# A change to a kernel

A Trainium2 kernel in raw Bass. Each change is traced through the code before it is run; then its result is given, and at the end why.

## The inputs

From the reference program:

~~~python
D_MODEL = 1024
BATCH = 1
SEQ = 512
DEPTH = 1
SSM_HEADS = 16
SSM_HEAD_DIM = 64
SSM_WIDTH = SSM_HEADS * SSM_HEAD_DIM
SSM_GROUPS = 2
SSM_STATE = 128
CONV_WIDTH = 4
CHUNK = 128
CONV_DIM = SSM_WIDTH + 2 * SSM_GROUPS * SSM_STATE
ATT_HEADS = 16
ATT_HEAD_DIM = 64
ATT_WIDTH = ATT_HEADS * ATT_HEAD_DIM
Q_BLOCK = 128
MIX_WIDTH = SSM_WIDTH + ATT_WIDTH
D_FF = 4 * D_MODEL
SPLITS = [SSM_WIDTH,
          SSM_WIDTH + CONV_DIM,
          SSM_WIDTH + CONV_DIM + SSM_HEADS,
          SSM_WIDTH + CONV_DIM + SSM_HEADS + ATT_WIDTH,
          SSM_WIDTH + CONV_DIM + SSM_HEADS + 2 * ATT_WIDTH,
          SSM_WIDTH + CONV_DIM + SSM_HEADS + 3 * ATT_WIDTH]
IN_COLS = SPLITS[-1] + ATT_HEADS
DEEPNORM_ALPHA = (2.0 * DEPTH) ** 0.25
DEEPNORM_BETA = (8.0 * DEPTH) ** -0.25
LN_EPS = 1e-5
RMS_EPS = 1e-5
CHUNK_2 = 64
N_PREV_CHUNKS = 8
BAND = N_PREV_CHUNKS + 1
D_MIX = D_MODEL
HEAD_DIM = 64
ATTN_WIDTH = D_MIX // 2
N_ATTN_HEADS = ATTN_WIDTH // HEAD_DIM
CONV_K = 3
def setup_inputs(seed=0):
    out = dict(first_inputs(seed))
    for name, value in second_inputs(seed + 1).items():
        if name != "x":
            out[name + "_2"] = value
    return out
def setup_inputs(seed=0):
    import zlib
    import numpy as np
    out = dict(_drawn_inputs(seed))
    spreads = {}
    factors = {'b_ada': 2.808,
     'conv_b': 8.0,
     'ssm_norm_w': 2.728,
     'ln1_b': 4.015,
     'ln2_b': 4.179,
     'q_norm_g_2': 8.0,
     'k_norm_g_2': 8.0,
     'rel_bias_2': 8.0}
    for name, (base, spread) in spreads.items():
        noise = np.random.default_rng([zlib.crc32(name.encode()), seed]).standard_normal(out[name].shape)
        drawn = base * np.exp(spread * noise) if base else spread * noise
        out[name] = __import__('jax').numpy.asarray(drawn.astype(out[name].dtype))
    for name, factor in factors.items():
        out[name] = (out[name] * factor).astype(out[name].dtype)
    return out
~~~

## The kernel

This version passes the check below. Parts that the changes do not touch are left out, as marked.

~~~python
from contextlib import ExitStack
import numpy as np
import concourse.bass as bass
from concourse import mybir
F32 = mybir.dt.float32
F32R = mybir.dt.float32r
ALU = mybir.AluOpType
ACT = mybir.ActivationFunctionType
AX = mybir.AxisListType.X
P = 128
S = 512
D = 1024
TB = S // P
KT = D // P
SSM_W, SSM_H, HD, ST = 1024, 16, 64, 128
# ... lines 16 to 34 left out
U_XBC = 1
# ... lines 36 to 40 left out
U_WO1 = U_QK1 + 6
U_WO2 = U_WO1 + 4
# ... lines 43 to 45 left out
U_CP = U_QKV2 + 6
U_WO3 = U_CP + 4
U_FF2 = U_WO3 + 4
UNITS = U_FF2 + 8 * QUARTERS
N_ADA, ADA_EARLY = 24, 8
N_LATE = N_ADA - ADA_EARLY
N_XBC = (1, 0)
N_V = (4, 0)
N_WO2 = (5, 1)
# ... lines 55 to 60 left out
P_WO3 = P_FF1 + 2 * QUARTERS + 3
P_FF2 = P_WO3 + 2
T_H, T_SSM, T_ATT, T_X1 = 0, 8, 16, 24
# ... lines 64 to 74 stand in the diff
XS_ORDER = (8, 9, 0, 2, 4, 6, 1, 3, 5, 7)
SSM_BANKS = (0, 1, 2, 3, 4, 5, 0, 1)
ADA_COL = 256
# ... lines 78 to 87 left out
LATE_FIRST = 6
LATE_STEP = (1, 2, 3, 5, 6, 7, 9, 10, 11, 13)
class Link:
    def __init__(self, eng, sem):
        self.eng, self.sem, self.n, self.extra = eng, sem, 0, 0
    def __call__(self, ins):
        self.n += 1
        ins.then_inc(self.sem, 1)
# ... lines 96 to 101 left out
def build(nc, x, c, w_ada, b_ada, w_in, conv_w, conv_b, dt_bias, a_log, d_skip, ssm_norm_w, f_bias,
# ... lines 103 to 105 left out
    with ExitStack() as ctx:
        def sb(name, shape, dt=F32):
            return ctx.enter_context(nc.sbuf_tensor(name, shape, dt))
        def sem(name):
            return ctx.enter_context(nc.semaphore(name))
        bank = [ctx.enter_context(nc.psum_tensor(f"bank{b}", [P, 512], F32)) for b in range(8)]
# ... lines 112 to 117 left out
        a_hi, a_lo = [None] * 2, [None] * 2
        for n in (1, 0):
            a_hi[n], a_lo[n] = sb(f"a_hi{n}", [P, KT, S], F32R), sb(f"a_lo{n}", [P, KT, S], F32R)
        tmp = sb("tmp", [P, 2, S])
# ... lines 122 to 128 left out
        def view(at, *dims):
            n = int(np.prod(dims))
            v = arena[:, at:at + n]
            if len(dims) == 2:
                v = v.rearrange("p (a b) -> p a b", a=dims[0])
            elif len(dims) == 3:
                v = v.rearrange("p (a b c) -> p a b c", a=dims[0], b=dims[1])
            return v
        xtok = view(18432, TB, D)
        ada = view(0, 4, KT, 512)
        xbc = view(4096, CT, S)
        dtf = view(19456, 6, S)
        xs = view(10240, TB, D)
        btok = view(18432, TB, 2, ST)
        xc = view(19456, 1024)
        xd = view(20480, 1024)
        prev = view(21504, 1024)
        cbm = view(16384, 4, 2 * P)
        ada_late = [[view(18432 + 2048 * n, 2048) for n in range(2)], [view(10240 + 2048 * n, 2048) for n in range(2)]]
# ... lines 148 to 154 stand in the diff
        x1 = view(14336, TB, D)
        row = view(18432, 4, D)
        rl = view(0, 2, S)
        qkv2 = view(4096, 3, TB, 512)
        sq2 = view(0, TB, 512)
        qkT2 = view(10240, 2, 4, S)
        cp = view(18432, 8, S)
        relt = view(2048, 2, H2, P)
# ... lines 163 to 169 stand in the diff
        keep = masks[:, 0]
        hide = masks[:, 1]
        poolw = masks
        ones = sb("ones", [P, P])
        vec_in = view(16384, 2, P)
        c_rows = view(16640, P)
        dt_raw = view(16768, KT, DT_W)
# ... lines 177 to 181 left out
        dta = tmp[:, 0].rearrange("p (a b) -> p a b", a=8)
        ex2 = sb("ex", [P, 2, 3, SSM_H])
        st = sb("st", [P, 16])
        head_rs = sb("head_rs", [P, 64])
        st2 = sb("st2", [P, 64])
        stat = sb("stat", [P, 8, 6])
        mv = sb("mv", [P, TB, 2])
        nhalf = sb("nhalf", [P, 64])
# ... lines 190 to 195 stand in the diff
        V_ATT, V_N1, V_N2, V_CW2, V_PS, V_QG, V_KG, V_C = 0, 8, 16, 24, 30, 32, 33, 34
        V_LN = (42, 58)
        mxs, rsum, rinv = sb("mxs", [P, 2, 4]), sb("rsum", [P, 2, 4]), sb("rinv", [P, 2, 4])
        landed = [sem("landed0"), sem("landed1")]
        dt_hi_made, dt_made, x0_lo = sem("dt_hi_made"), sem("dt_made"), sem("x0_lo")
        w_hi_made, w_lo_made, ticks = sem("w_hi_made"), sem("w_lo_made"), sem("ticks")
# ... lines 202 to 204 left out
        tile_made, a_hi_made, a_lo_made = sem("tile_made"), sem("a_hi_made"), sem("a_lo_made")
# ... lines 206 to 213 left out
        late_sum, col_mm, late_made = sem("late_sum"), sem("col_mm"), sem("late_made")
# ... lines 215 to 221 left out
        ex_in, ex_made, xc_made, xd_made = sem("ex_in"), sem("ex_made"), sem("xc_made"), sem("xd_made")
        y_mm, st_mm, prev_made, y_made = sem("y_mm"), sem("st_mm"), sem("prev_made"), sem("y_made")
        y_sq, rs_made = sem("y_sq"), sem("rs_made")
# ... lines 225 to 230 stand in the diff
        cp_read, rrow_mm, rrow_made, r2_made, xhat_made = sem("cp_read"), sem("rrow_mm"), sem("rrow_made"), sem("r2_made"), sem("xhat_made")
        ln_shift, xhat_last = sem("ln_shift"), sem("xhat_last")
        ln_var, ln_rs, ln_made, sum_made = sem("ln_var"), sem("ln_rs"), sem("ln_made"), sem("sum_made")
# ... lines 234 to 253 left out
        def late_place(n):
            at_ = 256 * (n % 2)
            return tmp[:, n // 2 % 2, at_:at_ + 256]
        def late_slot(n):
            return ada_late[n >= LATE_FIRST][n % 2]
# ... lines 259 to 265 left out
            return k_split[:, min(p, 1), half], k_split[:, min(p, 1), 2 + half]
        def own(half):
# ... lines 268 to 273 stand in the diff
        @block.sync
        def _(sp):
            def load(i, per, u0, src, k, split=True):
                if split and not (isinstance(i, int) and i * per + u0 < 3):
                    sp.wait_ge(w_lo_made, at(i, per, u0 - 1))
                sp.dma_start(raw[:, u0 % 2].rearrange("p (k n) -> p k n", k=k), src).then_inc(landed[u0 % 2], 16)
            def columns(i, per, u0, w, col, split=True):
                load(i, per, u0, w[:, :, bass.ds(col, 256)], 8, split)
# ... lines 282 to 286 left out
            def late_ada(n):
                if n < 2:
                    sp.wait_ge(y_mm, 4)
                else:
                    sp.wait_ge(late_sum, n - 1)
                if n in (LATE_FIRST, LATE_FIRST + 1):
                    sp.wait_ge(y_sq, 4)
                    sp.wait_ge(turned, R_SSM + 8)
                col = 256 * (ADA_EARLY + n)
                sp.dma_start(late_slot(n).rearrange("p (k n) -> p k n", k=8), w_ada_v[:, :, col:col + 256])\
                    .then_inc(late_in[n % 2], 16)
# ... lines 298 to 377 left out
        def _(pool):
# ... lines 379 to 480 left out
            pool.tensor_tensor(dt_lo, dt_raw, dt_hi.bitcast(F32), ALU.subtract).then_inc(dt_made, 1)
            for part in range(4):
# ... lines 483 to 485 left out
                ins = pool.tensor_tensor(w_lo[:, U_XBC % 2, cols], raw[:, U_XBC % 2, cols], w_hi[:, U_XBC % 2, cols].bitcast(F32), ALU.subtract)
                ins.then_inc(x0_lo if part < 2 else w_lo_made, 1)
# ... lines 488 to 494 left out
            for u in range(U_QK, U_V + 4):
                lo(u)
                if u == U_V:
                    pool.wait_ge(cum_out, 32)
# ... lines 499 to 510 stand in the diff
            lo(U_WO2 + 1)
            rms_root(1, RMS_EPS)
            lo(U_WO2 + 2)
            load_row(1, ln1_g)
            load_row(2, ln1_b)
            pool_weights()
            lo(U_WO2 + 3)
            lo(U_WO2 + 4)
# ... lines 519 to 550 left out
        def _(act):
            link = Link(act, act_link)
            def hi(u0, i=0, per=0, late=0):
                act.wait_ge(landed[u0 % 2], at(i, 8 * per, 16 * (u0 // 2 + u0 % 2 + pairs_loaded(u0))))
                if not (isinstance(i, int) and i * per + u0 < 3):
                    act.wait_ge(ticks, at(i, 2 * per, 2 * u0 - 2 + late))
                act.activation(w_hi[:, u0 % 2], raw[:, u0 % 2], ACT.Copy).then_inc(w_hi_made, 1)
            def turned_hi(r0, buf, k, b, scale, bias=None):
                act.wait_ge(turned, r0 + k + 1)
                if bias is None:
                    act.activation(a_hi[buf][:, k], bank[b][:], ACT.Copy, scale=scale).then_inc(a_hi_made, 1)
                else:
                    act.activation(a_hi[buf][:, k], bank[b][:], ACT.Identity, scale=scale, bias=bias).then_inc(a_hi_made, 1)
            def normalize(turn, t):
                act.wait_ge(ln_shift, 3 * turn + t + 1)
                act.activation(x1[:, t], x1[:, t], ACT.Identity, scale=st[:, 8 + t:9 + t], bias=st2[:, 4 + t:5 + t]).then_inc(xhat_made, 1)
            def turned_affine(r0, t0, buf, scale, bias):
                def rest(k):
                    act.wait_ge(a_hi_made, t0 + k + 1)
                    if t0 + k >= 2:
                        act.wait_ge(a_lo_made, t0 + k - 1)
                    act.activation(tmp[:, k % 2], a_hi[buf][:, k].bitcast(F32), ACT.Identity, scale=-1.0, bias=bias(k)).then_inc(tile_made, 1)
# ... lines 573 to 577 left out
            def read_rows(u0, s, dst, scale=None):
                for t in range(TB):
                    act.wait_ge(ticks, 2 * u0 + 3 + t // 2)
                    act.activation(dst(t), bank[4 * s + t][:], ACT.Copy, scale=scale(t) if scale else 1.0).then_inc(evac[s], 1)
            def squares(turn, src, junk, after, n):
                for t in range(TB):
                    act.wait_ge(after, n(t))
                    act.activation(junk, src[:, t], ACT.Square, accum_out=st[:, t:t + 1]).then_inc(y_sq, 1)
# ... lines 586 to 597 stand in the diff
                for m, (b, n) in enumerate(zip(PT_BANKS[h // 16], (4, 4, 2))):
                    act.wait_ge(pt_t, 3 * h + m + 1)
                    act.activation(dst[:, 512 * m:512 * m + n * P], bank[b][:, 0:n * P], ACT.Copy).then_inc(pt_made, 1)
            def feed_forward(u0, m0, n0, i, units):
                for b in range(2):
                    for j in range(4):
                        if j == 2:
                            hi(u0 + 2 * b + 2, i, 8)
                        elif b and j == 0:
                            hi(u0 + 3, i, 8)
                        k = 4 * b + j
                        act.wait_ge(ticks, at(i, 16, 2 * (u0 + 2 * b) + j + 1))
# ... lines 610 to 612 left out
                        act.activation(a_hi[1][:, k], rl[:, k % 2], ACT.Square).then_inc(a_hi_made, 1)
                for b in range(5, units):
                    hi(u0 + b, i, 8)
            def small_vectors():
                act.wait_ge(cleared, 2)
                for at_, src, n, side in ((V_BADA, b_ada, 48, 0), (V_CONVB, conv_b, CT, 0),
# ... lines 619 to 622 left out
                    act.dma_start(vec_in[at_:at_ + n, side, :], src.rearrange("a (k p) -> (a k) p", k=n)).then_inc(vecs_in, 16)
# ... lines 624 to 632 left out
            def g_row(turn, b, place):
                for half in range(2):
                    act.wait_ge(g_mm, 2 * turn + half + 1)
                    act.activation(row[:, place, 512 * half:512 * half + 512], bank[b + half][:], ACT.Copy).then_inc(g_made, 1)
# ... lines 637 to 649 left out
            def copy_xs(m):
                b = XS_ORDER[m]
                act.wait_ge(xs_t, m + 1)
                dst = xs[:, b // 2, 512 * (b % 2):512 * (b % 2) + 512] if b < 8 else \
# ... lines 654 to 710 left out
            def split_hi(n, b):
                pair = n // 2
# ... lines 713 to 738 left out
            def read_v(d):
                act.wait_ge(ticks, 2 * U_V + 2 * d + 2)
                for n in range(2):
                    act.activation(vtok[:, 2 * (d - 2) + n, 512:1024], bank[V_BANKS[d - 2][n]][:], ACT.Copy).then_inc(evac[1], 1)
            read_v(2)
            def wo1_tile(n):
                act.wait_ge(ticks, 2 * U_WO1 + 2 * (n // 2) + 2)
                if n == 0:
                    act.wait_ge(rs_made, 1)
                    act.wait_ge(late_sum, N_LATE)
                t, half = n % 4, n // 4
                act.activation(yacc[:, t, 512 * half:512 * half + 512], bank[n % 2][:], ACT.Copy,
                               scale=st[:, 4 + t:5 + t]).then_inc(yacc_read, 1)
# ... lines 752 to 754 left out
            for s in range(18):
                if s == 2:
                    read_v(3)
                elif 3 <= s < 15:
                    split_hi(s + 1, (s - 1) % 2)
                elif s == 16:
                    wo1_tile(0)
                    wo1_tile(1)
                if s == 1:
                    hi(U_QK1, late=1)
# ... lines 765 to 770 stand in the diff
                if s % 2 == 0 and 2 <= s < 14:
# ... lines 772 to 796 stand in the diff
            for t in range(TB - 1):
                normalize(0, t)
            hi(U_FF1 + 1)
            turned_affine(R_X1, T_X1, 0, lambda k: mod[:, 48 + k:49 + k], lambda k: mod[:, 56 + k:57 + k])
# ... lines 801 to 817 left out
            act.activation(tmp[:, 1], bank[4][:], ACT.Copy).then_inc(rrow_made, 1)
            hi(U_CP + 1)
            act.wait_ge(rel_flip, 1)
            for n in range(2):
                for half in range(2):
                    act.activation(relt[:, 1 - n, 4 * half:4 * half + 4].rearrange("p s k -> p (s k)"), bank[REL_BANKS[n][half]][:], ACT.Copy)\
                        .then_inc(bias_made, 1)
            hi(U_CP + 2)
            for n, band in enumerate((band_q, band_k)):
                act.wait_ge(q2_made, 4 * n + 4)
                for half in range(2):
                    act.dma_start(band[other(half)], qkT2[own(half), n]).then_inc(band_in[n], 16)
# ... lines 830 to 837 stand in the diff
                        b, o = SB[q]
                        return bank[b][:, o:o + (q + 1) * P]
                    probabilities(16 + s - 1, score, prob2[:, (s - 1) % 2])
                if s in (2, 3):
                    mix_hi(s - 2)
                elif s in (6, 7):
# ... lines 844 to 852 stand in the diff
                if k == 4:
                    hi(U_FF2 + 1)
                turned_hi(R_N3, 0, k, N3_BANKS[k], v1[:, V_N2 + k:V_N2 + k + 1])
            squares(3, x1, junk, evac[0], lambda t: 4 * (N_WO3[0] + 1))
# ... lines 857 to 860 left out
        def _(dve):
            link = Link(dve, dve_link)
            def tile_lo(t0, m0, buf, k, i=0, per=0):
                dve.wait_ge(a_hi_made, at(i, per, t0 + 1))
                dve.tensor_tensor(a_lo[buf][:, k], tmp[:, m0 % 2], a_hi[buf][:, k].bitcast(F32), ALU.subtract)\
                    .then_inc(a_lo_made, 1)
            def tmp_free(t0, i=0, per=0):
                if not (isinstance(i, int) and i * per + t0 < 2):
                    dve.wait_ge(a_lo_made, at(i, per, t0 - 1))
            def split_affine(m0, buf, scale):
                for k in range(KT):
                    dve.wait_ge(tile_made, m0 + k + 1)
                    dve.scalar_tensor_tensor(a_lo[buf][:, k], bank[k][:], scale(k), tmp[:, k % 2], ALU.mult, ALU.add).then_inc(a_lo_made, 1)
            def split_turned(t0, buf, scale, banks, k0=0):
                for k in range(len(banks)):
                    dve.wait_ge(a_hi_made, t0 + k + 1)
                    dve.scalar_tensor_tensor(a_lo[buf][:, k0 + k], bank[banks[k]][:], scale(k), a_hi[buf][:, k0 + k].bitcast(F32),
                                             ALU.mult, ALU.subtract).then_inc(a_lo_made, 1)
            def maxima(h, src):
                if h:
                    dve.wait_ge(mx_made, h)
                for q in range(TB):
                    ins = dve.reduce_max(rinv[:, 0, q:q + 1], src(q), AX)
                link(ins)
# ... lines 885 to 898 stand in the diff
                    link(ins)
                    link(dve.bn_aggr(mv[:, t], stat[:, 2 * t:2 * t + 2].rearrange("p a b -> p (a b)")))
                    dve.tensor_scalar(mv[:, t, 1:2], mv[:, t, 1:2], LN_EPS, None, ALU.add).then_inc(ln_var, 1)
            def shift(turn, t):
                dve.wait_ge(ln_rs, 4 * turn + t + 1)
                dve.scalar_tensor_tensor(st2[:, 4 + t:5 + t], mv[:, t, 0:1], -1.0, st[:, 8 + t:9 + t], ALU.mult, ALU.mult).then_inc(ln_shift, 1)
            def normalize_last(turn):
                t = TB - 1
                dve.wait_ge(ln_rs, 4 * turn + TB)
                for half in range(2):
                    part = x1[:, t, 512 * half:512 * half + 512]
                    dve.tensor_scalar(part, part, mv[:, t, 0:1], st[:, 8 + t:9 + t], ALU.subtract, ALU.mult).then_inc(xhat_last, 1)
            def gain(turn):
                dve.wait_ge(turned, (R_X1, R_N2)[turn] + 8)
                dve.wait_ge(rows_in, 32 * turn + 32)
                for t in range(TB):
                    link(dve.tensor_tensor(x1[:, t], x1[:, t], row[:, 1], ALU.mult))
                    dve.tensor_tensor(x1[:, t], x1[:, t], row[:, 2], ALU.add).then_inc(ln_made, 1)
            def wait_row(u0, p0, t, i=0, u_per=0, p_per=0):
                if t % 2 == 0:
                    dve.wait_ge(even_done, at(i, 2 * p_per, 2 * p0 + t // 2 + 1))
                else:
                    dve.wait_ge(ticks, at(i, 2 * u_per, 2 * u0 + 3 + t // 2))
            def feed_forward(u0, t0, m0, n0, p0, i, add):
                for b in range(2):
                    for j in range(4):
# ... lines 925 to 927 left out
                        dve.tensor_tensor(tmp[:, k % 2], rl[:, k % 2], rl[:, k % 2], ALU.mult).then_inc(tile_made, 1)
                        dve.wait_ge(tile_made, at(i, 8, m0 + k + 1))
                        tile_lo(t0 + k, m0 + k, 1, k, i, 8)
                for b in range(2):
                    for t in range(TB):
# ... lines 933 to 953 stand in the diff
                dve.wait_ge(vecs_t, 1)
                dve.tensor_copy(vec[:].rearrange("p a b -> p (a b)"), bank[7][:, 0:256]).then_inc(vecs_made, 1)
                dve.wait_ge(vecs_made, 1)
                for n in range(1, 4):
                    before = [(ada_in[n], 16)] + ([(col_mm, n - 1)] if n >= 2 else [])
                    weigh(tmp[:, n % 2], lambda k: ada[:, n, k], before, ada_sum)
                dve.wait_ge(col_mm, 4)
                dve.tensor_tensor(mod[:, 0:8], bank[7][:, 256:264], v0[:, V_BADA:V_BADA + 8], ALU.add)
                dve.scalar_tensor_tensor(mod[:, 8:16], bank[7][:, 264:272], 1.0, v0[:, V_BADA + 8:V_BADA + 16], ALU.add, ALU.add).then_inc(mod_made, 1)
# ... lines 963 to 967 left out
            def late_mod():
# ... lines 969 to 974 left out
                dve.tensor_tensor(mod[:, 56:64], mod[:, 56:64], mod[:, 24:32], ALU.add).then_inc(late_made, 1)
# ... lines 976 to 1008 left out
            def convolve(n):
                q = XBC_ORDER[n]
                dve.wait_ge(tap_made, n + 1)
                for lag in (1, 2, 3):
                    w = V_CONVW + (3 - lag) * CT + q
                    ins = dve.scalar_tensor_tensor(xbc[:, q, lag:], bank[XBC_BANK[n % 4]][:, 0:S - lag], v0[:, w:w + 1],
# ... lines 1015 to 1033 left out
            def ssd():
# ... lines 1035 to 1056 left out
                for ch in range(TB):
# ... lines 1058 to 1065 left out
                    if ch:
                        for g in range(2):
                            part = slice(512 * g, 512 * g + 512)
                            d = e[:, 0, 8 * g:8 * g + 8].unsqueeze(2).broadcast_to([P, 8, HD])
                            ins = dve.tensor_tensor(by_head(off[:, part]), by_head(bank[2 + g][:]), d, ALU.mult)
# ... lines 1071 to 1090 left out
            def split_lo(n, b):
                for half in range(2):
                    rows_ = own(half)
# ... lines 1094 to 1131 left out
            def pooling(n):
                for n in (n,):
                    u = cp[:, 6 + n]
                    src, at_ = u, 0
                    for lag in (1, 2) if n == 0 else (1, 2, 4, 8):
                        dst = cp[:, at_]
                        link(dve.tensor_copy(dst[:, 0:lag], src[:, 0:lag]))
                        link(dve.tensor_tensor(dst[:, lag:], src[:, lag:], src[:, 0:S - lag], ALU.add))
                        src, at_ = dst, 1 - at_
                    for po, place, w in ((0, at_, 2 if n == 0 else 8), (64, 1 - at_, 4 if n == 0 else 16)):
# ... lines 1142 to 1144 left out
                        ins = dve.scalar_tensor_tensor(u[h, 16:], cp[h, place, 16:], 1.0 / w, u[h, 16:], ALU.mult, ALU.subtract)
# ... lines 1146 to 1168 left out
            dve.wait_ge(a_lo_made, T_H + 8)
# ... lines 1170 to 1180 left out
            for half in range(2):
                split_turned(T_SSM + 4 * half, 1, lambda k: v0[:, V_SSM + 4 * half + k:V_SSM + 4 * half + k + 1],
                             SSM_BANKS[4 * half:4 * half + 4], 4 * half)
                split_lo(2 + half, 6 + half)
            for n in range(LATE_FIRST):
                late_ada(n)
            for s in range(18):
                if 1 <= s < 17:
# ... lines 1189 to 1202 stand in the diff
                ins = dve.tensor_tensor(yacc[:, t], yacc[:, t], row[:, 0], ALU.mult)
            link(ins)
            dve.wait_ge(xre_in, 16)
            for t in range(TB):
                link(dve.scalar_tensor_tensor(yacc[:, t], xre[:, t], ALPHA, yacc[:, t], ALU.mult, ALU.add))
            dve.wait_ge(rs_made, 2)
            dve.wait_ge(g_made, 2)
            for half in range(2):
                for t in range(TB):
                    part = slice(512 * half, 512 * half + 512)
                    wait_row(U_WO2 + 2 * half, P_WO2 + half, t)
# ... lines 1214 to 1217 left out
                    dve.wait_ge(evac[half], 4 * N_WO2[half] + t + 1)
                    dve.tensor_tensor(x1[:, t, part], x1[:, t, part], yacc[:, t, part], ALU.add).then_inc(sum_made, 1)
# ... lines 1220 to 1227 left out
            def accumulate(b, t, part):
                dve.tensor_tensor(yacc[:, t, part], bank[4 * b + t][:], yacc[:, t, part], ALU.add).then_inc(evac[b], 1)
# ... lines 1230 to 1271 left out
            for n in range(2):
                for k in range(4):
                    dve.wait_ge(q2_t, 4 * n + k + 1)
                    dve.tensor_scalar(qkT2[:, n, k], bank[3 + k][:], v1[:, V_QG + n:V_QG + n + 1],
                                      HD ** -0.5 if n == 0 else 1.0, ALU.mult, ALU.mult).then_inc(q2_made, 1)
                if n == 0:
                    read_cp(1)
            for s in range(10):
# ... lines 1280 to 1283 left out
                elif s == 3:
                    mix_lo(0)
                    read_pool(1)
                elif 4 <= s < 8:
                    read_cp(s)
                if s == 4:
                    mix_lo(1)
# ... lines 1291 to 1299 stand in the diff
                    maxima(16 + s, lambda q: bank[SB[q][0]][:, SB[q][1]:SB[q][1] + (q + 1) * P])
                if s < 2:
                    dve.wait_ge(cp_read, s + 1)
                    pooling(s)
# ... lines 1304 to 1310 stand in the diff
                    wait_row(U_WO3 + 2 * half, P_WO3 + half, t)
                    dve.tensor_tensor(part, bank[4 * (1 - half) + t][:], part, ALU.add).then_inc(evac[1 - half], 1)
                split_turned(T_N3 + 4 * half, 0, lambda k: v1[:, V_N2 + 4 * half + k:V_N2 + 4 * half + k + 1], N3_BANKS[4 * half:4 * half + 4], 4 * half)
            def add_scaled(b, t, part):
                dve.scalar_tensor_tensor(x1[:, t, part], bank[4 * b + t][:], st[:, 12 + t:13 + t], x1[:, t, part],
                                         ALU.mult, ALU.add).then_inc(evac[b], 1)
# ... lines 1317 to 1320 left out
        def _(pe):
# ... lines 1322 to 1325 left out
            def column_tile(u0, n, act_buf, dst, t0=None, i=0, per=0):
# ... lines 1327 to 1329 left out
                for k in range(KT):
                    if t0 is not None:
                        pe.wait_ge(a_lo_made, t0 + k + 1)
# ... lines 1333 to 1335 left out
                last.then_inc(ticks, 1)
# ... lines 1337 to 1355 left out
            def row_half(u0, b, s, act_buf, kk0, first, final, wait=None, i=0, per=0):
                slot = (u0 + b) % 2
                pe.wait_ge(w_lo_made, at(i, per, u0 + b + 1))
                order = [(k, t) for k in range(4) for t in range(TB)] if b == 0 else [(k, t) for t in range(TB) for k in range(4)]
                for m, (k, t) in enumerate(order):
                    kk = kk0 + k
                    if wait and t == 0:
                        pe.wait_ge(a_lo_made, wait(kk))
                    a = slice(P * t, P * t + P)
                    w = slice(512 * k, 512 * k + 512)
                    last = three(bank[4 * s + t][:], a_hi[act_buf][:, kk, a], a_lo[act_buf][:, kk, a],
                                 w_hi[:, slot, w], w_lo[:, slot, w], first and k == 0, final and k == 3)
                    if m % 8 == 7:
                        last.then_inc(ticks, 1)
                    elif b == 1 and m % 8 == 3:
                        last.then_inc(even_done, 1)
            def row_pair(u0, s, n_use, act_buf, t0=None, i=0, per=0, uses=0, tstep=0):
                if n_use:
                    pe.wait_ge(evac[s], at(i, 4 * uses, 4 * n_use))
                for b in range(2):
                    wait = None if t0 is None else lambda kk: at(i, tstep, t0 + kk + 1)
                    row_half(u0, b, s, act_buf, 4 * b, b == 0, b == 1, wait, i, per)
# ... lines 1378 to 1396 left out
            def wo1_half(d, b):
                u = U_WO1 + 2 * (d // 2) + b
                pe.wait_ge(w_lo_made, u + 1)
                for n in (2 * d, 2 * d + 1):
# ... lines 1401 to 1405 left out
                    for k in range(4):
                        a, w, kk = slice(P * (n % 4), P * (n % 4) + P), slice(512 * k, 512 * k + 512), 4 * b + k
                        last = three(bank[n % 2][:], a_hi[1][:, kk, a], a_lo[1][:, kk, a],
                                     w_hi[:, u % 2, w], w_lo[:, u % 2, w], kk == 0, kk == KT - 1)
                last.then_inc(ticks, 1)
            def sum_columns(src, b, col, n, signal):
                for h in range(n):
                    last = pe.matmul(bank[b][:, col + h:col + h + 1], src[:, P * h:P * h + P], ones[:, 0:1], start=True, stop=True)
                last.then_inc(signal, 1)
            def late_columns(n):
                pe.wait_ge(late_sum, n + 1)
                sum_columns(late_place(n), 6, ADA_COL + 2 * n, 2, col_mm)
            def turn(src, n=KT, first=0, banks=range(KT)):
                for k in range(first, first + n):
                    for t in range(TB):
                        last = pe.transpose(bank[banks[k]][:, P * t:P * t + P], src[:, t, P * k:P * k + P], ident[:])
                    last.then_inc(turned, 1)
# ... lines 1423 to 1425 left out
            def probs_t(h, src):
                pe.wait_ge(p_made, 4 * h + 4)
                for b in range(10):
                    m, o = b // 4, b % 4
                    if o == 0 and h:
                        pe.wait_ge(pt_made, 3 * (h - 1) + m + 1)
                        if m == 2:
                            pe.wait_ge(o_made, h)
                    last = pe.transpose(bank[PT_BANKS[h // 16][m]][:, o * P:o * P + P], src[:, b * P:b * P + P], ident[:])
                    if b in (3, 7, 9):
# ... lines 1436 to 1446 stand in the diff
                    for k in range(4):
                        m = col + 4 * half + k
                        last = pe.matmul(bank[b + half][:, k * P:k * P + P], mod[:, m:m + 1].broadcast_to([P, P]), ident[:],
                                         start=True, stop=True)
                    last.then_inc(g_mm, 1)
# ... lines 1452 to 1484 left out
            def turn_xs(m):
# ... lines 1486 to 1489 left out
                for k in range(4):
                    if b < 8:
                        src = xbc[:, 4 * (b % 2) + k, P * (b // 2):P * (b // 2) + P]
                    else:
                        t, g = 2 * (b - 8) + k // 2, k % 2
                        src = xbc[:, 8 + g, P * t:P * t + P]
# ... lines 1496 to 1511 left out
            def z_half(d, b):
                u = U_Z + 2 * (d // 2) + b
                pe.wait_ge(w_lo_made, u + 1)
                for n in (2 * d, 2 * d + 1):
                    if b == 0 and d:
                        pe.wait_ge(z_read, n - 1)
                    for k in range(4):
                        a, w, kk = slice(P * (n % 4), P * (n % 4) + P), slice(512 * k, 512 * k + 512), 4 * b + k
# ... lines 1520 to 1570 left out
            def v_half(d, b):
                u = U_V + 2 + b
                pe.wait_ge(w_lo_made, u + 1)
                for n in range(2):
                    for k in range(4):
                        t, w, kk = 2 * (d - 2) + n, slice(512 * k, 512 * k + 512), 4 * b + k
# ... lines 1577 to 1580 left out
            def fox_scores(h):
                pair, half = h // 2, h % 2
# ... lines 1583 to 1587 left out
                for q in range(TB):
                    b, o = SB[q]
                    rows_, n = slice(P * q, P * q + P), (q + 1) * P
# ... lines 1591 to 1613 left out
            for s in range(18):
# ... lines 1615 to 1636 left out
                elif s - 1 in LATE_STEP:
                    late_columns(LATE_FIRST + LATE_STEP.index(s - 1))
                if s < 16:
                    fox_scores(s)
            wo1_half(2, 0)
# ... lines 1642 to 1661 stand in the diff
                    for b in range(2):
                        column_pair(u0 + 2 * b, b, n0[b], 0, t_act if b == 0 else None, i=i, per=8, uses=2)
                    for b in range(2):
                        row_pair(u0 + 4 + 2 * b, b, n0[b] + 1, 1, t0 if b == 0 else None, i=i, per=8, uses=2, tstep=8)
            feed_forward(U_FF1, T_X1, T_HID1, N_FF1)
            turn_blocks(1, N_QKV2)
            pe.wait_ge(a_lo_made, T_N2 + 4)
            row_pair(U_QKV2, 0, N_QKV2[0], 0, T_N2)
            row_pair(U_QKV2 + 2, 1, N_QKV2[1], 0)
# ... lines 1671 to 1678 left out
            def cp_part(n, k0, k1):
# ... lines 1680 to 1688 left out
                if k1 == KT:
                    last.then_inc(ticks, 1)
# ... lines 1691 to 1721 left out
            for s in range(10):
# ... lines 1723 to 1728 left out
                if s == 8:
                    pe.wait_ge(w_lo_made, U_WO3 + 1)
                    pe.wait_ge(a_lo_made, T_MIX + 4)
# ... lines 1732 to 1741 left out
                if s < 8:
# ... lines 1743 to 1750 left out
                    rows_, copied, tile = own(s % 2), other(s % 2), s // 2
                    here = qkT2[rows_, 0, tile], qkT2[rows_, 1, tile]
                    there = (band_q[copied, tile], band_k[copied, tile]) if s else here
                    for q, (q_, k_) in ((1, here), (2, there), (3, here), (0, there)):
                        b, o = SB[q]
                        n = (q + 1) * P
                        last = pe.matmul(bank[b][:, o:o + n], q_[:, P * q:P * q + P], k_[:, 0:n], start=True, stop=True)
# ... lines 1758 to 1768 stand in the diff
            row_half(U_WO3 + 2, 1, 0, 1, 0, False, True)
            pe.wait_ge(a_lo_made, T_N3 + 4)
# ... lines 1771 to 1776 left out
            feed_forward(U_FF2, T_N3, T_HID2, N_FF2)
# ... lines 1778 to 1796 left out
~~~

## The check

Each version is built for the chip and then run in the instruction-level simulator with its race detector on. The run must end, and the outputs must be finite and agree with the reference within bounds. A version can fail by a data race, a semaphore race, a deadlock, NaN or inf, wrong values, a read of memory that it has not written, or a refusal by the build. The simulator fills memory that was never written with NaN and refuses most reads of bytes that still belong to an earlier tile.

## Change 1, to the kernel above

~~~diff
--- before.py
+++ after.py
@@ -64,11 +64,10 @@
 T_HID1 = 32
 T_N2 = T_HID1 + 32
 T_MIX = T_N2 + 8
-T_N3 = T_MIX + 8
+T_N3 = T_MIX + 4
 T_HID2 = T_N3 + 8
 M_H, M_X1, M_HID1, M_N2, M_MIX, M_HID2 = 0, 8, 16, 48, 56, 60
-R_H, R_SSM, R_ATT, R_X1, R_N2, R_ATT2, R_N3 = 0, 8, 16, 24, 32, 40, 44
-ATT_BANKS = (6, 7, 2, 3, 6, 7, 4, 5)
+R_H, R_SSM, R_X1, R_N2, R_N3 = 0, 8, 16, 24, 32
 XS_BANKS = (4, 5)
 XBC_BANK = (1, 2, 3, 0)
 XBC_ORDER = (8, 9, 10, 11, 0, 1, 2, 3, 4, 5, 6, 7)
@@ -148,7 +147,9 @@
         off = view(5120, 1024)
         yacc = view(10240, TB, D)
         vtok = view(0, TB, D)
-        att = view(4096, TB, D)
+        att = view(4096, KT, S)
+        inv_row = view(19712, S)
+        square_sum = view(20224, S)
         prob = view(18432, 1280)
         probT = view(20992, 1280)
         xre = view(0, TB, D)
@@ -163,7 +164,8 @@
         rel_row = view(22272, 256)
         prob2 = view(4096, 2, 1280)
         prob2T = view(6656, 1280)
-        att2 = view(0, TB, 512)
+        inv_row2 = view(0, S)
+        att2 = view(512, 2, S)
         ident = sb("ident", [P, P])
         flip = sb("flip", [P, P])
         masks = sb("masks", [P, 2, P])
@@ -190,6 +192,7 @@
         pinv = sb("pinv", [P, 2, 16])
         acs_d = nc.dram_tensor("acs_d", (16, S), F32).ap()
         ncum_d = nc.dram_tensor("ncum_d", (2, 16, S), F32R).ap()
+        inv_d = nc.dram_tensor("inv_d", (2, S), F32).ap()
         ext_d = nc.dram_tensor("ext_d", (H2, 512), F32).ap()
         v0, v1 = vec[:, 0, :], vec[:, 1, :]
         V_BADA, V_CONVW, V_CONVB, V_SSM = 0, 48, 96, 108
@@ -225,6 +228,9 @@
         cum_in = [sem("cum_in0"), sem("cum_in1")]
         qk_hi, qk_lo, ones_set, zeros_set = sem("qk_hi"), sem("qk_lo"), sem("ones_set"), sem("zeros_set")
         cum_hi = sem("cum_hi")
+        inv_made, inv_out, inv_in = sem("inv_made"), sem("inv_out"), sem("inv_in")
+        band_hi, band_lo = sem("band_hi"), sem("band_lo")
+        square_made, square_added, square_mm = sem("square_made"), sem("square_added"), sem("square_mm")
         s_mm, mx_made, p_made = sem("s_mm"), sem("mx_made"), sem("p_made")
         pt_t, pt_made, o_mm, o_made = sem("pt_t"), sem("pt_made"), sem("o_mm"), sem("o_made")
         rows_in, g_mm, g_made, xre_in, acc0 = sem("rows_in"), sem("g_mm"), sem("g_made"), sem("xre_in"), sem("acc0")
@@ -268,6 +274,15 @@
             return slice(HD * half, HD * half + HD)
         def other(half):
             return slice(HD - HD * half, P - HD * half)
+        def by_query(features, side):
+            return features.rearrange("p (q n) -> p q n", q=TB)[:, (slice(0, 4, 3), slice(1, 3))[side]]
+        def inverse_rows(h, side):
+            rows_ = (inv_row if h < 16 else inv_row2)[own(h % 2)]
+            return rows_.rearrange("p (n q) -> p q n", q=TB)[:, (slice(0, 4, 3), slice(1, 3))[side]]
+        def value_out(side):
+            return bank[3][own(side), 256:512].rearrange("p (q n) -> p q n", q=2)
+        def att_pair(h):
+            return att[:, h // 2] if h < 16 else att2[:, h // 2 % 2]
         band_q, band_k = a_hi[1][:, 0:4].bitcast(F32), a_lo[1][:, 0:4].bitcast(F32)
         dt_hi = a_hi[1][:, 0].rearrange("p (k n) -> p k n", k=KT)
         dt_lo = a_lo[1][:, 0].rearrange("p (k n) -> p k n", k=KT)
@@ -499,12 +514,25 @@
                     cum_rows(0)
                     cum_rows(1)
             rms_root(0, RMS_EPS)
+            def add_squares(pair):
+                pool.wait_ge(square_made, pair + 1)
+                if pair == 1:
+                    ins = pool.tensor_tensor(square_sum, tmp[:, 0], tmp[:, 1], ALU.add)
+                else:
+                    pool.wait_ge(square_added, pair - 1)
+                    ins = pool.tensor_tensor(square_sum, square_sum, tmp[:, pair % 2], ALU.add)
+                ins.then_inc(square_added, 1)
             for u in range(U_QK1, U_WO1 + 4):
+                if u == U_WO1 + 2:
+                    for pair in range(1, 4):
+                        add_squares(pair)
                 lo(u)
                 if u == U_QK1 + 1:
                     relative()
                 if U_QK1 + 1 <= u < U_WO1 + 1:
                     cum_rows(u - U_QK1 + 1)
+            for pair in range(4, KT):
+                add_squares(pair)
             pool.wait_ge(o_made, 16)
             pool.dma_start(xre, x_v).then_inc(xre_in, 16)
             lo(U_WO2)
@@ -586,12 +614,32 @@
                     act.wait_ge(y_sq, 4 * turn + t + 1)
             def probabilities(h, src, dst):
                 act.wait_ge(mx_made, h + 1)
-                if h >= 2:
-                    act.wait_ge(o_made, h - 1)
                 for q in range(TB):
                     n = (q + 1) * P
                     act.activation(dst[:, QO[q]:QO[q] + n], src(q), ACT.Exp, bias=mxs[:, h % 2, q:q + 1],
                                    accum_out=rsum[:, h % 2, q:q + 1]).then_inc(p_made, 1)
+            def send_inverse(h):
+                act.wait_ge(inv_made, h + 1)
+                if h >= 2:
+                    act.wait_ge(inv_in, 16 * (h - 1))
+                act.dma_start(inv_d[h % 2:h % 2 + 1].rearrange("a (p q) -> (a p) q", q=TB), rinv[:, 1]).then_inc(inv_out, 16)
+            def fetch_inverse(h):
+                act.wait_ge(inv_out, 16 * (h + 1))
+                if h >= 2:
+                    act.wait_ge(o_made, h - 1)
+                dst = inv_row if h < 16 else inv_row2
+                act.dma_start(dst[own(h % 2)], bass.AP(inv_d.tensor, S * (h % 2), [[0, HD], [1, S]])).then_inc(inv_in, 16)
+            def att_high(pair):
+                if pair == 0:
+                    act.wait_ge(ticks, 2 * U_WO1)
+                act.wait_ge(o_made, 2 * pair + 2)
+                act.activation(a_hi[0][:, pair], att[:, pair], ACT.Copy, scale=v1[:, V_ATT + pair:V_ATT + pair + 1]).then_inc(a_hi_made, 1)
+            def att_square(pair):
+                if pair < 2:
+                    act.wait_ge(col_mm, 4 + N_LATE)
+                else:
+                    act.wait_ge(square_added, max(pair - 2, 1))
+                act.activation(tmp[:, pair % 2], att[:, pair], ACT.Square).then_inc(square_made, 1)
             def copy_probT(h, dst):
                 if h:
                     act.wait_ge(o_mm, h)
@@ -765,6 +813,7 @@
                 elif s == 14:
                     hi(U_WO1 + 1)
                 if s >= 2:
+                    fetch_inverse(s - 2)
                     copy_probT(s - 2, probT)
                 if 1 <= s < 17:
                     probabilities(s - 1, score, prob)
@@ -772,25 +821,40 @@
                     hi(U_QK1 + s // 2)
                 elif s == 17:
                     hi(U_WO1 + 2, late=1)
-            hi(U_WO1 + 3)
+                if 1 <= s < 17:
+                    send_inverse(s - 1)
+                if s == 14:
+                    for pair in range(3):
+                        att_high(pair)
+                elif s == 15:
+                    for pair in range(2):
+                        att_high(3 + pair)
+                        att_square(pair)
+                elif s == 16:
+                    att_high(5)
+                    for pair in (2, 3):
+                        att_square(pair)
             wo1_tile(2)
             wo1_tile(3)
+            hi(U_WO1 + 3)
+            for pair in (4, 5):
+                att_square(pair)
             wo1_tile(4)
             wo1_tile(5)
+            for pair in (6, 7):
+                att_high(pair)
+                att_square(pair)
             g_row(0, 4, 0)
-            for k in range(4):
-                turned_hi(R_ATT, 1, k, ATT_BANKS[k], v1[:, V_ATT + k:V_ATT + k + 1])
             act.wait_ge(ext_out, 32)
-            g_row(1, 4, 3)
+            g_row(1, 6, 3)
+            act.wait_ge(square_mm, 1)
+            act.activation(st[:, 0:4], bank[2][:, 0:4], ACT.Copy).then_inc(y_sq, 4)
             act.wait_ge(ticks, 2 * U_WO1 + 7)
             hi(U_WO2)
             act.wait_ge(ticks, 2 * U_WO1 + 8)
             for n in (6, 7):
                 wo1_tile(n)
-            for k in range(4, KT):
-                turned_hi(R_ATT, 1, k, ATT_BANKS[k], v1[:, V_ATT + k:V_ATT + k + 1])
             hi(U_WO2 + 1)
-            squares(1, att, tmp[:].rearrange("p a b -> p (a b)"), o_made, lambda t: 16)
             hi(U_WO2 + 2)
             hi(U_WO2 + 3)
             hi(U_WO2 + 4)
@@ -830,8 +894,12 @@
             def mix_hi(j):
                 act.wait_ge(tile_made, M_MIX + j + 1)
                 act.activation(a_hi[1][:, MIX_K[j]], tmp[:, 0], ACT.Copy).then_inc(a_hi_made, 1)
+            def band_high(pair):
+                act.wait_ge(o_made, 16 + 2 * pair + 2)
+                act.activation(a_hi[1][:, pair], att2[:, pair % 2], ACT.Copy).then_inc(band_hi, 1)
             for s in range(10):
                 if s >= 2:
+                    fetch_inverse(16 + s - 2)
                     copy_probT(16 + s - 2, prob2T)
                 if 1 <= s < 9:
                     def score(q):
@@ -844,9 +912,12 @@
                     mix_hi(s - 4)
                 if s in (2, 5):
                     hi(U_CP + s // 3 + 3)
+                if 1 <= s < 9:
+                    send_inverse(16 + s - 1)
+                if s in (4, 6, 8):
+                    band_high(s // 2 - 2)
+            band_high(3)
             hi(U_WO3 + 1)
-            for k in range(4):
-                turned_hi(R_ATT2, 1, k, k, 1.0)
             for b in range(1, 4):
                 hi(U_WO3 + b + 1)
             for k in range(KT):
@@ -885,14 +956,24 @@
                 if h >= 2:
                     dve.wait_ge(p_made, 4 * (h - 1))
                 dve.tensor_scalar(mxs[:, h % 2], rinv[:, 0], -1.0, None, ALU.mult).then_inc(mx_made, 1)
-            def output(h, dst):
+            def inverse(h):
                 dve.wait_ge(p_made, 4 * h + 4)
                 if h:
-                    dve.wait_ge(o_made, h)
-                link(dve.reciprocal(rinv[:, 1], rsum[:, h % 2]))
+                    dve.wait_ge(inv_out, 16 * h)
+                dve.reciprocal(rinv[:, 1], rsum[:, h % 2]).then_inc(inv_made, 1)
+            def output(h):
                 dve.wait_ge(o_mm, h + 1)
-                dve.tensor_tensor(dst, bank[3][:, 256:512].rearrange("p (t d) -> p t d", t=TB),
-                                  rinv[:, 1].unsqueeze(2).broadcast_to([P, TB, HD]), ALU.mult).then_inc(o_made, 1)
+                dve.wait_ge(inv_in, 16 * (h + 1))
+                for side in range(2):
+                    last = dve.tensor_tensor(by_query(att_pair(h)[own(h % 2)], side), value_out(side), inverse_rows(h, side), ALU.mult)
+                last.then_inc(o_made, 1)
+            def att_low(pair):
+                dve.wait_ge(a_hi_made, T_ATT + pair + 1)
+                dve.scalar_tensor_tensor(a_lo[0][:, pair], att[:, pair], v1[:, V_ATT + pair:V_ATT + pair + 1],
+                                         a_hi[0][:, pair].bitcast(F32), ALU.mult, ALU.subtract).then_inc(a_lo_made, 1)
+            def band_low(pair):
+                dve.wait_ge(band_hi, pair + 1)
+                dve.tensor_tensor(a_lo[1][:, pair], att2[:, pair % 2], a_hi[1][:, pair].bitcast(F32), ALU.subtract).then_inc(band_lo, 1)
             def half_stats(t, half):
                 ins = dve.bn_stats(stat[:, 2 * t + half], x1[:, t, 512 * half:512 * half + 512])
                 if half:
@@ -933,21 +1014,23 @@
                         wait_row(u0 + 4 + 2 * b, p0 + b, t, i, 8, 2)
                         dve.wait_ge(evac[b], at(i, 8, 4 * (n0[b] + 1) + t))
                         add(b, t, slice(512 * b, 512 * b + 512))
-            def weigh(acc, src, before, signal, middle=None):
+            def weigh(acc, src, before, signal, middle=None, between=None):
                 for wait in before:
                     dve.wait_ge(*wait)
                 link(dve.tensor_scalar(acc, src(0), cact[:, 0:1], None, ALU.mult))
                 for k in range(1, KT):
                     if k == KT // 2 and middle:
                         dve.wait_ge(*middle)
+                    if k == KT // 2 and between is not None:
+                        inverse(between)
                     ins = dve.scalar_tensor_tensor(acc, src(k), cact[:, k:k + 1], acc, ALU.mult, ALU.add)
                     if k < KT - 1:
                         link(ins)
                     else:
                         ins.then_inc(signal, 1)
-            def late_ada(n):
+            def late_ada(n, between=None):
                 before = [(late_in[n % 2], 16 * (n // 2 + 1))] + ([(col_mm, 4 + n - 3)] if n >= 4 else [])
-                weigh(late_place(n), lambda k: late_slot(n)[:, 256 * k:256 * k + 256], before, late_sum)
+                weigh(late_place(n), lambda k: late_slot(n)[:, 256 * k:256 * k + 256], before, late_sum, between=between)
             def start():
                 dve.wait_ge(c_made, 1)
                 weigh(tmp[:, 0], lambda k: ada[:, 0, k], [(ada_half[0], 16)], ada_sum, (ada_half[1], 16))
@@ -1189,14 +1272,24 @@
                     fox_maxima(s - 1)
                 if 3 <= s < 15:
                     split_lo(s + 1, (s - 1) % 2)
-                if s in LATE_STEP:
-                    late_ada(LATE_FIRST + LATE_STEP.index(s))
+                if s == 15:
+                    for pair in range(3):
+                        att_low(pair)
                 elif s == 16:
                     late_mod()
+                if s in LATE_STEP:
+                    late_ada(LATE_FIRST + LATE_STEP.index(s), s - 1)
+                elif 1 <= s < 17:
+                    inverse(s - 1)
+                if s == 16:
+                    att_low(3)
+                    att_low(4)
+                elif s == 17:
+                    att_low(5)
                 if s >= 2:
-                    h = s - 2
-                    output(h, att[:, :, h * HD:h * HD + HD])
-            split_turned(T_ATT, 1, lambda k: v1[:, V_ATT + k:V_ATT + k + 1], ATT_BANKS)
+                    output(s - 2)
+            att_low(6)
+            att_low(7)
             dve.wait_ge(g_made, 2)
             dve.wait_ge(yacc_read, 8)
             for t in range(TB):
@@ -1291,9 +1384,12 @@
                 elif s in (6, 7):
                     gate_conv(s - 6)
                     mix_lo(s - 4)
+                if 1 <= s < 9:
+                    inverse(16 + s - 1)
+                if s in (4, 6, 8):
+                    band_low(s // 2 - 2)
                 if s >= 2:
-                    h = s - 2
-                    output(16 + h, att2[:, :, h * HD:h * HD + HD])
+                    output(16 + s - 2)
                 if s < 8:
                     dve.wait_ge(s_mm, 16 + s + 1)
                     add_relative(s)
@@ -1304,7 +1400,7 @@
                 elif s in (4, 5):
                     dve.wait_ge(cp_read, s + 1)
                     short_conv(s - 4)
-            split_turned(T_MIX + 4, 1, lambda k: 1.0, range(4))
+            band_low(3)
             for half in range(2):
                 for t in range(TB):
                     part = x1[:, t, 512 * half:512 * half + 512]
@@ -1436,11 +1532,17 @@
                         last.then_inc(pt_t, 1)
             def values(h, pT, v):
                 pe.wait_ge(pt_made, 3 * h + 3)
-                for q in range(TB):
-                    for k in range(q + 1):
-                        b = q * (q + 1) // 2 + k
-                        last = pe.matmul(bank[3][:, 256 + q * HD:256 + q * HD + HD], pT[:, b * P:b * P + P], v(k),
-                                         start=k == 0, stop=k == q)
+                blocks = pT.rearrange("p (b n) -> p b n", n=P)
+                for k in range(TB):
+                    if k == 0:
+                        pe.matmul(value_out(0), v(k), blocks[:, 0:7:6], start=True, stop=False)
+                        pe.matmul(value_out(1), v(k), blocks[:, 1:4:2], start=True, stop=False)
+                    else:
+                        last = pe.matmul(value_out(0)[:, 1], v(k), blocks[:, 6 + k], start=False, stop=k == 3)
+                        if k == 1:
+                            pe.matmul(value_out(1), v(k), blocks[:, 2:5:2], start=False, stop=False)
+                        elif k == 2:
+                            pe.matmul(value_out(1)[:, 1], v(k), blocks[:, 5], start=False, stop=True)
                 last.then_inc(o_mm, 1)
             def g_row(col, b):
                 for half in range(2):
@@ -1642,20 +1744,20 @@
             pe.wait_ge(late_made, 1)
             g_row(16, 4)
             wo1_half(2, 1)
+            pe.wait_ge(pt_made, 48)
+            g_row(40, 6)
             wo1_half(3, 0)
-            pe.wait_ge(pt_made, 48)
-            pe.wait_ge(o_made, 16)
-            turn(att, 4, 0, ATT_BANKS)
-            pe.wait_ge(g_made, 2)
-            g_row(40, 4)
+            pe.wait_ge(square_added, 7)
+            for t in range(TB):
+                last = pe.matmul(bank[2][:, t:t + 1], square_sum[:, P * t:P * t + P], ones[:, 0:1], start=True, stop=True)
+            last.then_inc(square_mm, 1)
             wo1_half(3, 1)
             pe.wait_ge(g_made, 4)
-            pe.wait_ge(a_lo_made, T_ATT + 4)
-            turn(att, 4, 4, ATT_BANKS)
+            pe.wait_ge(o_made, 16)
+            pe.wait_ge(y_sq, 8)
             pe.wait_ge(yacc_read, 8)
-            row_pair(U_WO2, 0, N_WO2[0], 1, T_ATT)
-            pe.wait_ge(a_lo_made, T_ATT + 8)
-            row_pair(U_WO2 + 2, 1, N_WO2[1], 1)
+            row_pair(U_WO2, 0, N_WO2[0], 0, T_ATT)
+            row_pair(U_WO2 + 2, 1, N_WO2[1], 0)
             turn_blocks(0, N_FF1)
             def feed_forward(u0, t_act, t0, n0):
                 with pe.Fori(0, QUARTERS) as i:
@@ -1758,11 +1860,9 @@
                     last.then_inc(s_mm, 1)
             mix_rows(1)
             mix_rows(2)
-            pe.wait_ge(pt_made, 3 * 24)
             pe.wait_ge(o_made, 24)
-            turn(att2, 4)
-            row_half(U_WO3, 1, 1, 1, 0, False, True, lambda kk: T_MIX + 4 + kk + 1)
-            pe.wait_ge(a_lo_made, T_MIX + 8)
+            pe.wait_ge(band_lo, 4)
+            row_half(U_WO3, 1, 1, 1, 0, False, True)
             row_half(U_WO3 + 2, 0, 0, 1, 4, True, False)
             pe.wait_ge(evac[1], 4 * N_FF2[1])
             turn(x1, 4, 0, N3_BANKS)
~~~

### Trace

1. The diff in order.
- Constants: `T_N3` drops by 4; `R_ATT`, `R_ATT2` and `ATT_BANKS` go, so `R_X1, R_N2, R_N3` become 16, 24, 32.
- Views: `att` is feature-major (4096..8192); `inv_row` 19712..20224; `square_sum` 20224..20736; `inv_row2` 0..512; `att2` 512..1536. `inv_d` is new DRAM.
- Semaphores: `inv_made/out/in`, `band_hi/lo`, `square_*`.
- Helpers: `value_out` (bank 3, two partition halves), `by_query`, `inverse_rows`, `att_pair`.
- Pool: `add_squares`.
- ACT: `send_inverse`, `fetch_inverse`, `att_high`, `att_square`, `band_high`; `probabilities` loses its `o_made` wait; `g_row(1, 6, 3)`; `y_sq` raised by 4 from a copy of bank 2.
- DVE: `inverse`, a new `output`, `att_low`, `band_low`, `between` in `weigh`.
- PE: transposed `values`, a square sum in bank 2, WO2 on buffer 0, WO3 after `band_lo`.

2. Counts. Eight `turned` increments leave with `turn(att...)` and four with `turn(att2, 4)`: 24→16, 32→24, 44→32 agree. `a_hi_made` and `a_lo_made` keep eight at `T_ATT`, and the four band ones move to `band_hi`/`band_lo`, so `T_MIX + 4` agrees.

3. `values`. Block b = q(q+1)/2+k. k=0: `0:7:6` gives 0, 6 (queries 0, 3) and `1:4:2` gives 1, 3 (queries 1, 2). k=1: block 7, and 2, 4. k=2: 8 and 5. k=3: 9. All ten are used once. Do two open groups in bank 3 clear each other? Side 0 writes partitions 0-63 and side 1 writes 64-127; the Trainium skill's PSUM page has a starting matmul clear only the quadrants that it writes. They are independent. The bank-3 transposes of the next head wait `o_made, h`, and `values` waits `pt_made, 3 * h + 3`.

4. `output`. The input is PSUM at `own(side)`; the SBUF input and output are both at `own(h % 2)`. There is one PSUM input and one SBUF input, so no pair of SBUF inputs differs in quadrant. The order matches: `rinv[:, 1]` lands in `inv_d` as p*4+q, and `"p (n q) -> p q n"` reads query n of block q. Closed.

5. `probabilities` without `o_made`: can `rsum[h%2]` be overwritten before `inverse(h-2)` reads it? ACT ran `send_inverse(h-2)` earlier, which waits `inv_made, h-1`. `prob` is free because `copy_probT(h-1)` precedes it and waits `pt_t`. Closed. `inverse(h)` rewrites `rinv[:, 1]` after `inv_out, 16 * h`. Closed.

6. Deadlock in the ring. At s=5, ACT does `fetch_inverse(3)` (needs `inv_out` 64 and `o_made` 2), `copy_probT(3)`, `probabilities(4)`, `send_inverse(4)` (needs `inv_made` 5 and `inv_in` 48). DVE does `inverse(4)` (`inv_out` 64, sent at s=4), then `output(3)` (`inv_in` 64). Every requirement lies earlier. It closes at s=2 and at s=17 (`fetch_inverse(15)`, then `output(15)`) too.

7. How many fetches can be in flight on `inv_in`? `fetch_inverse(h)` is issued at s=h+2 and `fetch_inverse(h+1)` at s=h+3. Take h=12, hence s=14 and s=15. Between them ACT meets `pt_t` for head 12, `mx_made` 14, `inv_made` 14 and `inv_in, 16 * 12` (in `send_inverse(13)`); the three `att_high` calls need `o_made` at most 6. The second fetch itself waits `inv_out` 224 and `o_made` 12. None needs `inv_in` 208, the completion of fetch 12: `o_made` 12 is `output(11)`, which needs only `inv_in` 192. `probs_t(12)` also needs only `o_made` 12, and `inverse(13)` precedes `output(12)` on DVE.

So `output(12)`'s `dve.wait_ge(inv_in, 16 * (h + 1))`, 208, can be pending while fetches 12 and 13 both add to `inv_in` from 192. Part of each can make 208. They write different halves of `inv_row`, so a mixed count would release DVE over unfinished rows of fetch 12.

8. Does the order of the DMAs remove this? Between the two fetches lies `send_inverse(13)`, awaited through `inv_out`. The Trainium skill's DMA page says that an engine's semaphore write lands after that engine's earlier writes. With 128 and 64 partitions all sixteen engines take part, so on the chip the send's count may cover fetch 12. The same page gives no FIFO completion per issuer and asks for one semaphore per in-flight slot. As semaphore edges alone, fetch 12 and the wait on 208 remain unordered against fetch 13's increments. The kernel elsewhere alternates (`landed[u0 % 2]`, `late_in[n % 2]`); here the one `inv_in` carries both slots. The band loop (heads 16-23) repeats it. The suspicion stands as a semaphore race that a checker following only waits would report.

9. `inv_out` for comparison: `send_inverse(h+1)` follows `fetch_inverse(h)` on ACT only, but that fetch waits `inv_out, 16 * (h + 1)`. At most one send is outstanding. Closed.

10. Squares. `att_square(0), (1)` wait `col_mm` 20, so `tmp` is free. Pool adds 1..3 before `lo(U_WO1 + 2)`; ACT at s=16 needs `square_added` 1 for pairs 2 and 3. Pairs 4 and 5 need 2 and 3; pairs 6 and 7 need 4 and 5, which come after `lo(U_WO1 + 3)`, whose `hi` precedes. PE's sum waits `square_added, 7`, which implies `o_made` 16. Bank 2 is reused after `y_sq, 8`. Closed. The `then_inc(y_sq, 4)` increments by 4 from an ACT instruction; the skill's overview speaks of increments of 1 for compute, so a refusal is possible but not shown by a printed line.

11. Arena. `row[:, 1]` and `row[:, 2]` overlay `inv_row` and `square_sum`; Pool loads them after its `o_made, 16` wait and `rms_root(1, ...)`, whose waits are left out. `row[:, 0]` follows the end of `prob`. `row[:, 3]` overlays `probT`, after `att_high(7)` waited `o_made` 16.

12. Buffer 0. `att_high(0)` waits `ticks, 2 * U_WO1`, after the last QK1 column tile. WO2 reads buffer 0, and `turned_affine` rewrites it only after `turned` increments that follow WO2 in PE order. Closed.

13. Band. `att2` slot 0 takes pair 2 at DVE s=6, after `band_low(0)` at s=4, which itself waits `band_hi`. `band_high(pair)` overwrites `band_q[:, pair]` only after both heads of that tile are output. `band_low(3)` follows `output(23)`. Closed.

14. Weighing. Values, counts, arena and ring order close. The one open fault is `inv_in`: two fetches can be outstanding with a wait at the intermediate count, from the first heads on. The send between them may hide it on the chip, leaving doubt; the likelier forecast is a semaphore race.

Verdict before the run: it fails with a semaphore race (chance of passing: 42 in 100).

### Result

The version passed the check. It also gave the right result on a Trainium2 chip.

## Why change 1 passed

A near version deadlocked:

~~~text
DeadlockException: Deadlock detected!
simulate(): machine quiescent with 43 timeline(s) still parked — deadlock:
  core 0 I-1663: parked on SemWait { wait: SyncWait { sync_type: semaphore, id: 186, ant_name: Some("square_added"), wait_mode: sem_ge_imm, wait_value: Some(1), wait_reg: None }, receive_overhead_ns: 8 }
  core 0 I-167: parked on SemWait { wait: SyncWait { sync_type: semaphore, id: 106, ant_name: Some("w_lo_made"), wait_mode: sem_ge_imm, wait_value: Some(26), wait_reg: None }, receive_overhead_ns: 0 }
[cut]
~~~

From that version to this one:

~~~diff
--- before.py
+++ after.py
@@ -515,13 +515,5 @@
                     cum_rows(1)
             rms_root(0, RMS_EPS)
-            for u in range(U_QK1, U_WO1 + 4):
-                lo(u)
-                if u == U_QK1 + 1:
-                    relative()
-                if U_QK1 + 1 <= u < U_WO1 + 1:
-                    cum_rows(u - U_QK1 + 1)
-            pool.wait_ge(o_made, 16)
-            pool.dma_start(xre, x_v).then_inc(xre_in, 16)
-            for pair in range(1, KT):
+            def add_squares(pair):
                 pool.wait_ge(square_made, pair + 1)
                 if pair == 1:
@@ -531,4 +523,17 @@
                     ins = pool.tensor_tensor(square_sum, square_sum, tmp[:, pair % 2], ALU.add)
                 ins.then_inc(square_added, 1)
+            for u in range(U_QK1, U_WO1 + 4):
+                if u == U_WO1 + 2:
+                    for pair in range(1, 4):
+                        add_squares(pair)
+                lo(u)
+                if u == U_QK1 + 1:
+                    relative()
+                if U_QK1 + 1 <= u < U_WO1 + 1:
+                    cum_rows(u - U_QK1 + 1)
+            for pair in range(4, KT):
+                add_squares(pair)
+            pool.wait_ge(o_made, 16)
+            pool.dma_start(xre, x_v).then_inc(xre_in, 16)
             lo(U_WO2)
             lo(U_WO2 + 1)
~~~

The easiest break is Pool's place in the square chain. At s == 16 ACT runs `att_square(2)`, which waits `square_added, max(pair - 2, 1)`, that is 1. Only after that, at s == 17, does ACT issue `hi(U_WO1 + 2, late=1)`. Pool must therefore add before `lo(U_WO1 + 2)`. The lines `if u == U_WO1 + 2:` and `for pair in range(1, 4): add_squares(pair)` do so; their inputs are squares 0 to 3, made at s == 15 and 16. Pairs 4 to 7 come after `lo(U_WO1 + 3)`, whose `hi` ACT issues before `att_square(4)`.

The near version added only after the whole loop of `lo` calls through `lo(U_WO1 + 3)` and after `pool.wait_ge(o_made, 16)`. Its message shows a wait for `square_added` 1, which in the printed code ACT reaches first, in `att_square(2)`. Pool would then lack `hi(U_WO1 + 2)`, and head 15's fetch at s == 17 never ran. The `w_lo_made` 26 wait is likely a consumer behind Pool.

The `inv_in` wait also holds. `fetch_inverse(h + 1)` waits for all of `send_inverse(h + 1)`, issued after `fetch_inverse(h)` on ACT. Both transfers use 16 engines (64 and 128 partitions). The Trainium skill's DMA page says that an engine's semaphore write lands after all its earlier writes, fetch h's increment included.

The trace in hindsight. Step 8 went wrong. It had the deciding facts, sixteen engines in both DMAs and a semaphore write that follows earlier writes, yet left fetch 12 and fetch 13 "unordered". It set those facts aside because the page denies FIFO completion per issuer. The page's example of that denial is a later DMA on one engine after an earlier one on sixteen; here `act.wait_ge(inv_out, 16 * (h + 1))` takes an increment from every engine, so fetch 12's data and its increments have landed before fetch 13 is issued. Step 7 likewise looked only for a wait on `inv_in` 208 and assumed that nothing else orders the count. Step 14 carried the error into the forecast. The passing run has the same lines, and no race was reported.

Step 10 closed the near version's fault correctly but briefly: it did not name `hi(U_WO1 + 2, late=1)` at s == 17 as the other half of the cycle. Its doubt over `then_inc(y_sq, 4)` was not borne out; the build accepted it.

To carry over. When two DMAs in flight share a semaphore, check whether a full wait on a DMA issued between them, on the same queue and the same engines, already covers the first. When a reduction moves to another engine, compare its place in that engine's program with the order in which its producer issues later work.
